# A change to a kernel

A Trainium2 kernel in raw Bass. Each change is traced through the code before it is run; then its result is given, and at the end why.

## The inputs

From the reference program:

~~~python
D_MODEL = 1024
BATCH = 1
SEQ = 256
DEPTH = 2
GRID_W = 64
CTX_LEN = 256
D_FF = ((8 * D_MODEL // 3 + 255) // 256) * 256
HALF_STEP = 0.5
N_MOD = 9
RMS_EPS = 1e-6
NEG_INF = -1e30
CONV_CH = D_MODEL // 4
CONV_K = 3
POOL_CH = D_MODEL // 4
POOL_WINDOWS = (2, 4, 8, 16)
POOL_GROUP = POOL_CH // 4
NA_HEAD_DIM = 64
NA_CH = D_MODEL // 2
NA_HEADS = NA_CH // NA_HEAD_DIM
NA_KH_MAX = 8
NA_KW = 16
NA_QC = 16
NA_KB = NA_QC + NA_KW - 1
D_MIX = CONV_CH + POOL_CH + NA_CH
OFF_B = CONV_CH
OFF_C = 2 * CONV_CH
OFF_P = 3 * CONV_CH
OFF_Q = 3 * CONV_CH + POOL_CH
OFF_K = OFF_Q + NA_CH
OFF_V = OFF_K + NA_CH
D_IN = OFF_V + NA_CH
HEAD_DIM = 64
SWA_Q_HEADS = 8
SWA_KV_HEADS = 2
SWA_WINDOW = 128
SB_HEADS = 8
SB_Q_BLOCK = 128
MOBA_HEADS = 8
MOBA_BLOCK = 256
MOBA_TOPK = 3
MOBA_Q_CHUNK = 16
BRANCH_WIDTH = 512
N_BRANCHES = 3
D_FF_2 = 2816
CONV_WIDTH = 3
ROPE_THETA = 10000.0
D_IN_2 = sum(IN_SIZES)
_drawn_inputs = setup_inputs
def setup_inputs(seed=0):
    out = dict(first_inputs(seed))
    for name, value in second_inputs(seed + 1).items():
        if name != "x":
            out[name + "_2"] = value
    return out
def setup_inputs(seed=0):
    import zlib
    import numpy as np
    out = dict(_drawn_inputs(seed))
    spreads = {}
    factors = {'b_mod': 2.696,
     'norm_g': 3.592,
     'rpb': 8.0,
     'norm_mix_2': 3.762,
     'sinks_2': 7.261,
     'norm_ffn_2': 2.798,
     'conv_b_2': 5.707,
     'norm_final_2': 2.822}
    for name, (base, spread) in spreads.items():
        noise = np.random.default_rng([zlib.crc32(name.encode()), seed]).standard_normal(out[name].shape)
        drawn = base * np.exp(spread * noise) if base else spread * noise
        out[name] = __import__('jax').numpy.asarray(drawn.astype(out[name].dtype))
    for name, factor in factors.items():
        out[name] = (out[name] * factor).astype(out[name].dtype)
    return out
~~~

## The kernel

This version passes the check below. Parts that the changes do not touch are left out, as marked.

~~~python
import concourse.bass as bass
from concourse import mybir
from contextlib import ExitStack
import numpy as np
F32 = mybir.dt.float32
F32R = mybir.dt.float32r
ALU = mybir.AluOpType
ACT = mybir.ActivationFunctionType
AX = mybir.AxisListType
P = 128
D = 1024
KD = D // P
S = 256
DEPTH = 2
DFF = 2816
FT = DFF // P
# ... lines 17 to 21 left out
N_IN = 20
N_QKV = 30
# ... lines 24 to 29 stand in the diff
Y_JOINT = 3
SLOTS = 4
AHEAD = 3
# ... lines 33 to 39 left out
def constant_table():
# ... lines 41 to 70 left out
    at, cols = 0, {}
# ... lines 72 to 79 left out
        self.kind, self.n, self.k, self.width, self.source, self.start = kind, n, k, width, source, start
        self.more = more
# ... lines 82 to 84 left out
def build_program(nc, x, c, ctx, c_ctx, w_mod, b_mod, norm_g, ffn_w_in, ffn_w_out, w_in, conv_w, pool_w,
                  pool_scale, rpb, w_out, final_g, norm_mix_2, w_in_2, b_gate_2, sinks_2, w_branch_2,
                  w_out_2, norm_ffn_2, w_up_2, conv_w_2, conv_b_2, w_down_2, norm_final_2, consts, out):
    K = 1024
    base = 17 * K
    region = {}
    at = base
    for name, size in (("x", 16 * K), ("h", 32 * K), ("g", 40 * K), ("raw", 16 * K), ("hi", 16 * K), ("lo", 16 * K),
                       ("mod", 16 * K), ("bias", 12 * K), ("vt", 9 * K + 256), ("scr", 16 * K)):
        region[name] = at
        at += size
    top = [at]
    def fixed(name, shape, dt, offset):
        return nc.alloc_sbuf_tensor_at(name, shape, dt, offset=offset)
# ... lines 99 to 102 left out
    X = fixed("X", [P, KD, 512], F32, region["x"])
# ... lines 104 to 107 left out
    U = fixed("U", [P, N_IN, 512], F32, region["g"])
# ... lines 109 to 120 left out
    quad_first = [fixed("quad_first0", [P, KD, QUAD], F32, region["h"]), fixed("quad_first1", [P, KD, QUAD], F32, region["h"] + 16 * K),
                  fixed("quad_first2", [P, KD, QUAD], F32, region["g"] + 24 * K)]
    X2 = fixed("X2", [P, KD, S], F32, region["x"] + 24 * K)
    gates = fixed("gates", [P, N_GATE, S], F32, region["x"])
    H2_hi = fixed("H2_hi", [P, KD, S], F32R, region["x"] + 32 * K)
    H2_lo = fixed("H2_lo", [P, KD, S], F32R, region["x"] + 40 * K)
    U2 = fixed("U2", [P, N_QKV, S], F32, region["g"])
    merged = fixed("merged", [P, KD, S], F32, region["g"] + 30 * K)
    T2 = fixed("T2", [P, KD, S], F32, region["g"] + 30 * K)
# ... lines 130 to 135 stand in the diff
    O_hi = fixed("O_hi", [P, 12, S], F32R, region["mod"])
    O_lo = fixed("O_lo", [P, 12, S], F32R, region["mod"] + 12 * K)
    tokens_out = fixed("tokens_out", [P, 2, D], F32, region["g"] + 16 * K)
    raw = fixed("raw", [P, SLOTS, 1024], F32, region["raw"])
    w_hi = fixed("w_hi", [P, SLOTS, 1024], F32R, region["hi"])
    w_lo = fixed("w_lo", [P, SLOTS, 1024], F32R, region["lo"])
    vt = fixed("vt", [P, 9 * S], F32, region["vt"])
    probs = fixed("probs", [P, 2, 2, 512], F32, region["scr"])
    probs_t = fixed("probs_t", [P, 2, 2, 512], F32, region["scr"] + 8 * K)
# ... lines 145 to 203 left out
    def vec(name, index, n=1):
        i = vec_at[name] + index
        return vecs[:, bass.ds(i, n)] if not isinstance(i, int) else vecs[:, i:i + n]
# ... lines 207 to 210 left out
    psum = nc.alloc_psum_tensor("psum", [P, 8, 512], F32)
    bank = [psum[:, b, :] for b in range(8)]
    STAT = bank[4]
# ... lines 214 to 216 left out
    def sem(name):
        return nc.alloc_semaphore(name)
# ... lines 219 to 228 left out
    hi_done = sem("hi_done")
    lo_done = sem("lo_done")
    acc_done = sem("acc_done")
    acc_free = sem("acc_free")
# ... lines 233 to 257 left out
    rstd_spread = sem("rstd_spread")
# ... lines 259 to 263 left out
    rs_copied = sem("rs_copied")
    half_done = sem("half_done")
    half_free = sem("half_free")
    n_mul = sem("n_mul")
    h_hi_done = sem("h_hi_done")
# ... lines 269 to 300 left out
    mix_pool = sem("mix_pool")
    mix_split = sem("mix_split")
# ... lines 303 to 308 stand in the diff
    final_mul = sem("final_mul")
    final_gain = sem("final_gain")
# ... lines 311 to 315 left out
    units = [0]
# ... lines 317 to 323 left out
        ph = Phase(kind, n, k, width, source, units[0], **more)
        ph.g0 = hidden[0]
        ph.gm0 = hidden[0] - GLU_TILES
        ph.h0 = splits[0] - KD
# ... lines 328 to 331 left out
        if kind in ("glu", "conv_glu"):
            hidden[0] += n // 2
        ph.two = width == S and (kind == "glu" or kind == "residual" and more.get("moving") == "g" and not more["stats"])
        ph.p0, ph.c0 = parts[0], copies[0]
# ... lines 336 to 339 left out
        before = [p for what, p in plan if what == "gemm"][-1:]
        ph.pend = before[0].quad0 + before[0].n // 4 - 1 if before and before[0].quads else None
# ... lines 342 to 353 left out
        ph.after_store = kind == "store" and bool(plan) and plan[-1][0] == "gemm" and plan[-1][1].kind == "store"
# ... lines 355 to 370 left out
    def norm(kind, **more):
        nm = dict(kind=kind, r=n_norm[0], h0=splits[0], a0=affines[0], x0=raws[0], rs0=rs_count[0],
                  sq0=sets["sq"], add0=sets["add"], set0=sets["set"], root0=sets["root"], half0=sets["half"], **more)
# ... lines 374 to 389 left out
        else:
            splits[0] += KD
            affines[0] += KD
            if kind in ("plain", "double"):
                raws[0] += KD
# ... lines 395 to 400 stand in the diff
        plan.append(("norm", nm))
        n_norm[0] += 1
# ... lines 403 to 422 left out
            gemm("glu" if conv_layer is None else "conv_glu", 2 * tiles, KD, width,
                 pair_source(w1, third), pair=True, layer=conv_layer, third=third, quads=quads_at.get(("glu", third)))
# ... lines 425 to 429 left out
    for layer in range(DEPTH):
# ... lines 431 to 451 left out
        fill = gemm("fill", 12, KD, width, tile_source(w_in[layer], tiles), moving="h", dst="U", tiles=tiles,
# ... lines 453 to 463 left out
    for layer in range(DEPTH):
        norm("double" if layer == 0 else "plain", gain=("norm_mix", layer * KD))
        gemm("store", SWA_TILES, KD, S, plain_source(w_in_2[layer]), moving="h", dst="U2", f0=0)
        fill = gemm("fill", N_QKV - SWA_TILES + N_GATE, KD, S, plain_source(w_in_2[layer], SWA_TILES * P), moving="h", dst="U2",
# ... lines 468 to 476 left out
        ffn(S, w_up_2[layer], w_down_2[layer], None, True, conv_layer=layer)
# ... lines 478 to 497 left out
    def add_job(at, j, start, weights, turn, values):
        at(start, "scores", j)
        at(start + weights, "weights", j)
        at(start + turn, "turn", j)
        at(start + values, "values", j)
        if j["what"] != "near" or j["qt"] == 1:
# ... lines 504 to 511 stand in the diff
        def at(tick, what, arg):
            ticks.setdefault(tick, []).append((what, arg))
        tick = 0
        last_of = {}
        for q in range(at_["fill"].n):
            parts = at_["fill"].more["widths"][q] // S
            for part in range(parts):
                at(tick, "unit", (q, part, parts))
                tick += 1
# ... lines 521 to 527 stand in the diff
        for pair in range(4):
            if two:
                jobs.append(new_job("ctx", pair, 0, layer))
            jobs += [new_job("near", pair, qt, layer) for qt in range(2)]
        for m, j in enumerate(jobs):
            if two:
# ... lines 534 to 541 stand in the diff
        steps = [("mix_step", k) for k in Y_ORDER]
        items = items[:last_turn] + [("conv_in", None), ("conv_out", None)] + steps[0:1] + [items[last_turn]] + steps[1:2] + \
            [("pooled", None)] + tail + items[last_value:] + steps[2:]
        at_["jobs"] = jobs
        return items
    def block2_items(at_):
        layer = at_["layer"]
        ticks = {}
        def at(tick, what, arg):
            ticks.setdefault(tick, []).append((what, arg))
        for q in range(at_["fill"].n):
            at(q, "unit", (q, 0, 1))
        for tick, tiles in ((0, (4,)), (1, (0, 1)), (2, (2, 3)), (17, (18, 19)), (20, (22, 23)), (24, (20, 21)), (26, (24, 25))):
            r = dict(tiles=tiles, r=counts["rope"])
# ... lines 556 to 559 left out
        for tick, j in ((4, 0), (12, 1), (14, 2), (25, 3), (28, 4)):
# ... lines 561 to 565 left out
        for pair in range(4):
# ... lines 567 to 569 left out
            at(12 + pair, "sb_scores", z)
            at(16 + pair // 2, "sb_log", z)
            at(19 + pair, "sb_remain", z)
            at(21 + pair, "sb_values", z)
            at(21 + pair, "sb_out", z)
        moba = [new_job("moba", pair, 0, layer) for pair in range(4)]
        for m, j in enumerate(moba):
            j["first"] = m == 0
            add_job(at, j, 25 + 4 * m, 2, 3, 4)
# ... lines 579 to 585 stand in the diff
        ph["bias0"] = counts["bias"]
        if ph["block"] == 1:
            counts["bias"] += 6
            ph["items"] = block1_items(ph)
        else:
            ph["items"] = block2_items(ph)
# ... lines 592 to 594 left out
        for what, arg in ph["items"]:
# ... lines 596 to 635 left out
    for kind, ph in plan:
# ... lines 637 to 656 left out
    def stored(at_, tile):
        ph = at_["fill"]
        tiles = ph.more["tiles"]
        return ph.start + (tiles.index(tile) + 1 if tile in tiles else 0)
# ... lines 661 to 663 left out
        what, hp = j["what"], j["pair"]
# ... lines 665 to 687 left out
    def spread_of(nm):
        return STAT[:, S:2 * S] if nm["kind"] == "double" else STAT[:, 0:S]
    def stat_width(nm):
        return 512 if nm["kind"] == "double" else nm.get("width", S)
    def moving_wait(ph, k):
        m = ph.more.get("moving", "h")
        if ph.kind == "branch" or m == "y":
            return None
        if m == "g":
            return g_lo_done, ph.more["hidden_end"] - ph.k + k + 1
        return h_lo_done, ph.h0 + k + 1
# ... lines 699 to 715 left out
        if ph.kind in ("glu",) or (m == "h" and ph.more.get("dst") == "U"):
# ... lines 717 to 727 left out
    def _(sp):
# ... lines 729 to 740 left out
        def load(ph, i, u):
            t = ph.start + u + ph.stride * i
            slot = (ph.start + u) % SLOTS
# ... lines 744 to 754 left out
        for kind, ph in plan:
# ... lines 756 to 785 left out
    def _(act):
        def split_ahead(ph, u, i):
            t = ph.start + u + AHEAD + ph.stride * i
            slot = (ph.start + u + AHEAD) % SLOTS
            if isinstance(t, int) and t >= total:
                return
            act.wait_ge(raw_in[slot], 16 * ((ph.start + u + AHEAD) // SLOTS + 1) + 16 // SLOTS * ph.stride * i)
            at_least(act, acc_done, t - 3)
            act.activation(w_hi[:, slot, :], raw[:, slot, :], ACT.Copy).then_inc(hi_done, 1)
# ... lines 795 to 808 left out
        def first_split(t):
            act.wait_ge(raw_in[t], 16)
            act.activation(w_hi[:, t, :], raw[:, t, :], ACT.Copy).then_inc(hi_done, 1)
# ... lines 812 to 834 left out
        def high_half(nm, s, k):
            seg = nm["seg"]
            act.wait_ge(n_mul, nm["a0"] + KD * s + k + 1)
            act.activation(H_hi[:, k, s * S:s * S + S], nm["tile"][:, k, :], ACT.Identity,
                           bias=modv[:, seg, 0, k, s:s + 1]).then_inc(h_hi_done, 1)
# ... lines 840 to 863 left out
        def act_gemm(ph):
            k = ph.kind
            squares = k == "residual" and ph.more["stats"]
            def square_after(f):
# ... lines 868 to 870 left out
                if "ends" in ph.more:
                    square(ph.more["norm_next"], f, src)
                    act.activation(T2[:, f, :], src, ACT.Copy, scale=vec("norm_final", f)).then_inc(final_gain, 1)
                    return
                square(ph.more["norm_next"], f, src, vec("final_g", f) if nm and nm["kind"] == "double" else None)
                if nm:
                    if nm["kind"] == "double":
                        act.wait_ge(gain_done, 1)
                    act.activation(XG_hi[:, f, :], src, ACT.Copy, scale=gain_of(nm, f)).then_inc(xg_hi, 1)
            width = ph.width
            if squares:
                act.activation(warm[:, ph.more["norm_next"]:ph.more["norm_next"] + 1], eps[:, 0:1], ACT.Sqrt)
            def step(i, first, last, n_units=ph.stride):
# ... lines 884 to 891 stand in the diff
                        square_after(4 * i + u - 1)
                    v = u
                    b = (ph.start + v) % 4
                    if k == "glu" and ph.two:
# ... lines 896 to 905 left out
                        act.activation(dst, bank[b][:, S:2 * S], ACT.Copy).then_inc(part_copied, 1)
                        for e in ((0, 1) if u == 3 else ()):
                            act.wait_ge(acc_free, step_end + 2 * e - 2)
                            act.activation(G_hi[:, 2 * i + e, 0:S], g32[:, e, 0:S], ACT.Copy).then_inc(g_hi_done, 1)
                    elif k == "glu":
# ... lines 911 to 915 left out
                        else:
                            act.wait_ge(acc_free, step_end + 2 * (v - 3))
                            act.activation(G_hi[:, 2 * i + v - 2, 0:width], g32[:, v - 2, 0:width],
                                           ACT.Copy).then_inc(g_hi_done, 1)
                    elif k == "conv_glu":
# ... lines 921 to 929 left out
                        if first and "raw_first" in ph.more:
                            act.wait_ge(rs_done, ph.more["raw_first"]["rs0"] + u + 1)
# ... lines 932 to 939 left out
                        act.activation(dst[:, u % 2, 0:S], bank[b][:, 0:S], ACT.Identity,
                                       scale=vec("conv_w_2", (layer * 3 + 2) * 2 * FT + f),
                                       bias=vec("conv_b_2", layer * 2 * FT + f)).then_inc(conv0_done, 1)
# ... lines 943 to 972 left out
        def act_norm_stats(nm):
# ... lines 974 to 977 left out
            if nm["kind"] == "first":
                act.wait_ge(tok_sq, 3)
                act.wait_ge(stat_done, 1)
                act.activation(rstd_tok[:, 0:4], row_sum[:, 0:4], ACT.Sqrt, scale=1.0 / D, bias=eps[:, 0:1]).then_inc(rms_done, 1)
# ... lines 982 to 984 left out
            act.wait_ge(stat_done, nm["set0"] + 1)
# ... lines 986 to 991 left out
        def act_norm(nm):
# ... lines 993 to 1006 left out
            if nm["kind"] == "first":
# ... lines 1008 to 1010 left out
                for k in range(KD):
                    act.wait_ge(n_mul, nm["a0"] + k + 1)
                    for s in range(2):
                        ins = act.activation(H_hi[:, k, s * S:s * S + S], T1[:, k, s * S:s * S + S], ACT.Identity,
                                             bias=modv[:, 0, 0, k, s:s + 1])
                    ins.then_inc(h_hi_done, 1)
                    if k == 1:
                        first_split(2)
            elif nm["kind"] == "mod":
                seg = nm["seg"]
                for k in range(KD):
                    act.wait_ge(n_mul, nm["a0"] + k + 1)
# ... lines 1023 to 1033 stand in the diff
            for j in range(2):
                act.activation(U[:, 4 + j, 0:w], U[:, j, 0:w], ACT.Copy,
                               scale=vec("conv_w", (layer * 3 + 1) * 2 + j)).then_inc(mix_act, 1)
        def act_pooled(mx):
            layer = mx["layer"]
            for s in range(mx["streams"]):
                act.wait_ge(mix_pe, mx["pe0"] + 2 * s + 2)
                for j in range(2):
                    act.activation(U[:, 6 + j, s * S:s * S + S], bank[4 + s][:, j * S:j * S + S], ACT.Copy,
                                   scale=vec("pool_scale", layer * 2 + j)).then_inc(mix_act, 1)
        def act_unit(at_, q, part, parts, split=True):
            ph = at_["fill"]
            if part == 0 and split:
                split_ahead(ph, q % 4, q // 4)
            if part == parts - 1:
                f = ph.more["tiles"][q]
# ... lines 1050 to 1055 stand in the diff
                    act.activation(U2[:, f, :], src, ACT.Copy).then_inc(acc_free, 1)
                else:
                    act.activation(gates[:, f - N_QKV, :], src, ACT.Identity,
                                   bias=vec("b_gate", at_["layer"] * N_GATE + f - N_QKV)).then_inc(acc_free, 1)
# ... lines 1060 to 1080 left out
        def act_turn(j):
# ... lines 1082 to 1085 left out
            act.activation(probs_t[:, n % 2, :, 0:w], turn2[:, :, 0:w], ACT.Copy).then_inc(pt_copy, 1)
# ... lines 1087 to 1092 left out
        def act_sb_log(z):
            j = z["pair"]
            act.wait_ge(sb_log, z["log0"] + 8 + j)
            act.activation(sb_e[j][:, :, :], sb_e[j][:, :, :], ACT.Ln, bias=ones[:, 0:1]).then_inc(sb_log, 1)
# ... lines 1097 to 1134 left out
        for kind, ph in plan:
# ... lines 1136 to 1146 left out
    def _(dve):
        def split_ahead(ph, u, i):
            t = ph.start + u + AHEAD + ph.stride * i
            slot = (ph.start + u + AHEAD) % SLOTS
            if isinstance(t, int) and t >= total:
                return
            dve.wait_ge(hi_done, t + 1)
            dve.tensor_tensor(w_lo[:, slot, :], raw[:, slot, :], w_hi[:, slot, :].bitcast(F32),
                              ALU.subtract).then_inc(lo_done, 1)
# ... lines 1156 to 1170 left out
            dve.tensor_tensor(gain2[:, :], vec("final_g", 0, KD), vec("norm_mix", 0, KD), ALU.mult).then_inc(gain_done, 1)
# ... lines 1172 to 1218 left out
        def first_split(t):
            dve.wait_ge(hi_done, t + 1)
            dve.tensor_tensor(w_lo[:, t, :], raw[:, t, :], w_hi[:, t, :].bitcast(F32), ALU.subtract).then_inc(lo_done, 1)
# ... lines 1222 to 1235 left out
        def first_norm(nm):
# ... lines 1237 to 1241 left out
            dve.wait_ge(rstd_spread, 1)
            for k in range(KD):
# ... lines 1244 to 1247 left out
                for s in range(2):
                    cols = slice(s * S, s * S + S)
                    ins = dve.scalar_tensor_tensor(T1[:, k, cols], X[:, k, cols], modv[:, 0, 1, k, s:s + 1], STAT[:, cols],
                                                   ALU.mult, ALU.mult)
# ... lines 1252 to 1263 stand in the diff
                for s in range(2):
                    cols = slice(s * S, s * S + S)
# ... lines 1266 to 1268 left out
                if k == 2:
                    first_split(2)
# ... lines 1271 to 1291 left out
        def spread_raw(ph, u):
# ... lines 1293 to 1295 left out
            dve.tensor_tensor(o, o, spread_copy[:, :], ALU.mult).then_inc(rs_done, 1)
# ... lines 1297 to 1304 left out
        def evict_half(ph, nm, s, u):
# ... lines 1306 to 1311 left out
            dve.scalar_tensor_tensor(X[:, f, cols], o[:, cols], modv[:, ph.more["seg"], 2, f, s:s + 1], X[:, f, cols],
                                     ALU.mult, ALU.add).then_inc(half_free if s == 0 else acc_free, 1)
# ... lines 1314 to 1365 left out
        def scaled_raw(ph, u):
            t = ph.start + u
            dve.wait_ge(acc_done, t + 1)
            dve.tensor_tensor(U2[:, ph.more["f0"] + u, :], bank[t % 4][:, 0:S], spread_copy[:, :], ALU.mult).then_inc(acc_free, 1)
        def dve_gemm(ph):
            k, width = ph.kind, ph.width
            nm_first = ph.more.get("raw_first")
            if nm_first:
                dve.wait_ge(rs_copied, nm_first["x0"] // KD + 1)
            if k == "residual":
                dve.wait_ge(acc_free, ph.start)
                if m_of(ph) == "merged":
                    dve.wait_ge(final_mul, KD)
                if ph.more["seg"] is not None:
                    dve.wait_ge(mod_ready, 2 * ph.more["seg"] + 2)
            def step(i, first, last, n_units=ph.stride):
                raw = first and nm_first is not None
                if raw and k == "conv_glu":
                    spread_raw(ph, 2)
                for u in range(n_units):
# ... lines 1386 to 1388 left out
                    if quad_now(ph, i, first) is not None:
                        early = first and k == "residual"
# ... lines 1391 to 1397 stand in the diff
                    if k == "glu" and ph.two:
                        dst = (sil if v < 2 else g32)[:, v % 2, 0:S]
                        dve.wait_ge(part_copied, ph.c0 + 4 * i + v + 1)
                        dve.tensor_tensor(dst, bank[b][:, 0:S], dst, ALU.add).then_inc(parts_added, 1)
                        if v >= 2:
                            dve.wait_ge(parts_added, ph.p0 + 4 * i + v + 1)
                            dve.wait_ge(silu_done, ph.g0 + 2 * i + v - 1)
                            dve.tensor_tensor(dst, dst, sil[:, v - 2, 0:S], ALU.mult).then_inc(acc_free, 2)
                    elif k == "glu":
                        if v >= 2:
# ... lines 1408 to 1411 left out
                            dve.tensor_tensor(g32[:, v - 2, 0:width], bank[b][:, 0:width], sil[:, v - 2, 0:width],
                                              ALU.mult).then_inc(acc_free, 2)
                    elif k == "conv_glu":
# ... lines 1415 to 1421 left out
                        dve.scalar_tensor_tensor(dst[:, 1:S], bank[b][:, 0:S - 1],
                                                 vec("conv_w_2", (layer * 3 + 1) * 2 * FT + f), dst[:, 1:S],
                                                 ALU.mult, ALU.add).then_inc(conv1_done, 1)
                        dve.wait_ge(conv1_done, m + 1)
                        dve.scalar_tensor_tensor(dst[:, 2:S], bank[b][:, 0:S - 2],
                                                 vec("conv_w_2", layer * 3 * 2 * FT + f), dst[:, 2:S],
                                                 ALU.mult, ALU.add).then_inc(acc_free, 1)
# ... lines 1429 to 1433 left out
                    elif k == "residual":
                        f = 4 * i + u
                        dve.wait_ge(acc_done, t + 1)
                        if ph.two and ph.more["seg"] is None:
                            dve.tensor_tensor(X2[:, f, :], bank[b][:, S:2 * S], X2[:, f, :], ALU.add).then_inc(parts_added, 1)
                            dve.wait_ge(parts_added, ph.p0 + f + 1)
                        elif ph.two:
                            dve.scalar_tensor_tensor(X[:, f, 0:S], bank[b][:, S:2 * S], modv[:, ph.more["seg"], 2, f, 0:1],
                                                     X[:, f, 0:S], ALU.mult, ALU.add).then_inc(parts_added, 1)
                            dve.wait_ge(parts_added, ph.p0 + f + 1)
                        if ph.more["seg"] is None:
                            dve.tensor_tensor(X2[:, f, :], bank[b][:, 0:S], X2[:, f, :], ALU.add).then_inc(acc_free, 1)
# ... lines 1446 to 1495 left out
        def dve_norm_stats(nm):
# ... lines 1497 to 1503 left out
            if nm["kind"] == "double":
                dve.wait_ge(stat_done, nm["set0"] + 1)
                dve.tensor_scalar(rstd_tok[:, 2:4], STAT[:, 0:2], EPS, None, ALU.mult).then_inc(rstd_done, 1)
                dve.wait_ge(rstd_done, nm["root0"] + 1)
                dve.tensor_tensor(rstd_tok[:, 2:4], rstd_tok[:, 2:4], STAT[:, 2:4], ALU.add).then_inc(stat_mixed, 1)
            dve.wait_ge(rms_done, nm["set0"] + 1)
# ... lines 1510 to 1512 left out
            dve.wait_ge(rstd_done, nm["root0"] + (2 if nm["kind"] == "double" else 1))
# ... lines 1514 to 1516 left out
        def dve_norm(nm):
# ... lines 1518 to 1532 left out
            if kind == "final":
                dve.wait_ge(rstd_done, nm["root0"] + 1)
                for fh in range(2):
                    dve.wait_ge(final_t, 2)
                    dve.tensor_scalar(tokens_out[:, 0, fh * 512:fh * 512 + 512], bank[4 + fh][:, :], rstd_tok[:, 0:1], None,
                                      ALU.mult).then_inc(final_copy, 1)
                return
            dve.wait_ge(rstd_spread, nm["set0"] + 1)
            if kind == "mod":
                dve.wait_ge(mod_ready, 2 * nm["seg"] + 1)
                seg = nm["seg"]
                for k in range(KD + 2):
                    if k < KD:
                        dve.scalar_tensor_tensor(T1[:, k, 0:S], X[:, k, 0:S], modv[:, seg, 1, k, 0:1], STAT[:, 0:S],
                                                 ALU.mult, ALU.mult).then_inc(n_mul, 1)
                    if k >= 2:
                        dve.wait_ge(h_hi_done, nm["h0"] + k - 1)
                        dve.scalar_tensor_tensor(H_lo[:, k - 2, 0:S], T1[:, k - 2, 0:S], modv[:, seg, 0, k - 2, 0:1],
                                                 H_hi[:, k - 2, 0:S].bitcast(F32), ALU.add, ALU.subtract).then_inc(h_lo_done, 1)
            else:
                dve.tensor_copy(spread_copy[:, :], spread_of(nm)).then_inc(rs_copied, 1)
                for k in range(KD):
                    if k == 4 and nm["next"].kind == "conv_glu":
                        dve.wait_ge(rs_copied, nm["x0"] // KD + 1)
                        spread_raw(nm["next"], 0)
                        spread_raw(nm["next"], 1)
                    if k == 6 and nm["next"].kind == "store":
# ... lines 1560 to 1571 stand in the diff
            dve.wait_ge(acc_free, mx["unit_of"][5])
            dve.tensor_tensor(U[:, 0:2, 0:w], U[:, 4:6, 0:w], U[:, 0:2, 0:w], ALU.mult).then_inc(mix_dve, 1)
            for j in range(2):
# ... lines 1575 to 1577 left out
                dve.scalar_tensor_tensor(y[:, :, 1:S], z[:, :, 0:S - 1], vec("conv_w", layer * 6 + j), y[:, :, 1:S],
                                         ALU.mult, ALU.add).then_inc(mix_dve, 1)
                dve.wait_ge(mix_dve, d0 + 2 * j + 2)
                dve.scalar_tensor_tensor(y[:, :, 0:S - 1], z[:, :, 1:S], vec("conv_w", layer * 6 + 4 + j), y[:, :, 0:S - 1],
                                         ALU.mult, ALU.add).then_inc(mix_dve, 1)
        def dve_conv_out(mx):
# ... lines 1584 to 1587 left out
            dve.tensor_tensor(y, y, U[:, 2:4, 0:w], ALU.mult).then_inc(mix_dve, 1)
# ... lines 1589 to 1609 left out
            w = P * (4 if at_["block"] == 1 else 2 * len(vt_tiles(at_, j)))
# ... lines 1611 to 1619 left out
        def dve_rope_add(at_, r):
            w, t0 = len(r["tiles"]), r["tiles"][0]
# ... lines 1622 to 1704 left out
            dve.scalar_tensor_tensor(sb_z[:, z["pair"], :, :], score2[:, :, 0:384], SCALE, mask, ALU.mult, ALU.add) \
# ... lines 1706 to 1717 left out
        def dve_attend(at_):
            for what, arg in at_["items"]:
                if what == "unit":
# ... lines 1721 to 1726 stand in the diff
                    dve_scores(at_, arg)
                elif what == "weights":
# ... lines 1729 to 1731 left out
                elif what == "bias":
# ... lines 1733 to 1756 left out
        for kind, ph in plan:
            if kind == "tokens":
                dve_tokens()
                dve_gains()
            elif kind == "mod_read":
# ... lines 1762 to 1769 stand in the diff
                dve_norm(ph)
            elif kind == "attend":
                dve_attend(ph)
    @blk.gpsimd
    def _(pool):
# ... lines 1775 to 1865 left out
        def pool_rope(r):
            w, t0 = len(r["tiles"]), r["tiles"][0]
# ... lines 1868 to 1870 left out
        def pool_norm(nm):
# ... lines 1872 to 1876 left out
            elif kind in ("plain", "double"):
                for k in range(KD):
                    pool.wait_ge(h_hi_done, nm["h0"] + k + 1)
                    pool.tensor_tensor(H2_lo[:, k, :], T2[:, k, :], H2_hi[:, k, :].bitcast(F32), ALU.subtract).then_inc(h_lo_done, 1)
        for kind, ph in plan:
# ... lines 1882 to 1899 left out
    def _(pe):
# ... lines 1901 to 1917 left out
                pe_vectors(tile)
        pe.wait_ge(s_ident, 16)
# ... lines 1920 to 1925 stand in the diff
                ins = pe.matmul(bank[5][32 * j:32 * j + 32, :], c_pad[:, 4 * half + j, :], weights[:, j, :],
                                start=half == 0, stop=half == 1)
            ins.then_inc(quad_pe, 1)
        def pe_ring_quad(q):
# ... lines 1930 to 1935 stand in the diff
            for u in range(4):
                ins = pe.transpose(bank[7][:, u * P:u * P + P], mod_rows[:, u * P:u * P + P], ident)
            ins.then_inc(quad_turned, 1)
        def pe_quads():
            pe.wait_ge(c_ready, 1)
            pe.wait_ge(init_copy, n_row_tiles + 8)
            for q in range(START_QUADS):
                if q < 3:
# ... lines 1944 to 1952 stand in the diff
            return product(o[:, 0:ph.width], slot, k, xh, xl, start, stop)
        def two_part(ph, b, k):
            both = H_both if ph.kind == "glu" else G_both if ph.more["seg"] is not None else G2_both
            wh, wl = (w[:, b, k * P:k * P + P] for w in (w_hi, w_lo))
# ... lines 1957 to 1966 left out
        def residual_halves(ph):
            nm, kk = ph.more["halves"], ph.k
            for s in range(2):
                cols = slice(s * S, s * S + S)
                for u in range(4):
                    t, b = ph.start + 4 + u, (ph.start + u) % 4
                    if s == 0:
                        pe.wait_ge(lo_done, t + 1)
# ... lines 1975 to 1988 left out
        def step_halved(ph):
# ... lines 1990 to 1995 left out
            def weights_of(u):
                pe.wait_ge(lo_done, ph.start + u + 1)
# ... lines 1998 to 2051 left out
        def raw_units(ph, n, nm):
# ... lines 2053 to 2056 left out
            for v in range(n):
                pe.wait_ge(lo_done, ph.start + v + 1)
# ... lines 2059 to 2072 left out
        def pe_gemm(ph):
# ... lines 2074 to 2077 left out
            def step(i, first, last, n_units=ph.stride):
                raw = ph.more.get("raw_first") if first or ph.kind == "store" else None
# ... lines 2080 to 2085 left out
                for u in range(n_units):
# ... lines 2087 to 2097 left out
                    if joint and u == 0:
# ... lines 2099 to 2102 left out
                            order = [(v, k) for v in range(joint) for k in range(kk - 2)] + \
                                    [(v, k) for k in range(kk - 2, kk) for v in range(joint)]
# ... lines 2105 to 2114 stand in the diff
                            wh, wl = (w[:, (b + v) % 4, k * P:k * P + P] for w in (w_hi, w_lo))
                            o = bank[(b + v) % 4][:, 0:width]
                            if ph.two:
                                ins = two_part(ph, (b + v) % 4, k)
# ... lines 2119 to 2124 stand in the diff
                        continue
                    if u < joint:
# ... lines 2127 to 2129 left out
                    pe.wait_ge(lo_done, t + 1)
# ... lines 2131 to 2151 left out
                    else:
                        for k in range(kk):
                            if v == 0 and (first and moving_wait(ph, k) or after_raw(ph, i)):
                                pe.wait_ge(*moving_wait(ph, k))
# ... lines 2156 to 2191 left out
        def pe_stats(nm):
            width = stat_width(nm)
            stat = stat_of(nm)
            if nm["kind"] == "final":
                pe.wait_ge(acc_free, total - 3)
            elif spread_read:
                pe.wait_ge(*spread_read[-1])
            pe.wait_ge(sq_added, nm["add0"] + KD - 2)
            for tb in range(width // P):
                pe.matmul(stat[:, tb:tb + 1], sq_sum[:, tb * P:tb * P + P], ones[:, 0:1], start=tb == 0, stop=False)
            pe.wait_ge(sq_done, nm["sq0"] + KD)
            for tb in range(width // P):
                ins = pe.matmul(stat[:, tb:tb + 1], sq[:, 1, tb * P:tb * P + P], ones[:, 0:1], start=False,
                                stop=tb == width // P - 1)
            ins.then_inc(stat_done, 1)
# ... lines 2207 to 2214 left out
        def pe_spread(nm):
            width = stat_width(nm)
            pe.wait_ge(diag_done, nm["set0"] + 1)
            pe.matmul(STAT[:, 0:width], ones[:, :], rstd_diag[:, 0:width // P, :], start=True, stop=True) \
              .then_inc(rstd_spread, 1)
            if nm["kind"] in ("mod", "first"):
                spread_read.append((n_mul, nm["a0"] + KD))
            elif nm["kind"] != "final":
                spread_read.append((acc_free, nm["next"].start + 4))
        def pe_norm_stats(nm):
            if "next" not in nm:
                if nm["kind"] == "final":
                    for f in FINAL_LATE:
                        final_turn(f)
# ... lines 2229 to 2237 stand in the diff
            pe.wait_ge(exp_done, at_["jobs"][-1]["n"] + 1)
            for s in range(mx["streams"]):
# ... lines 2240 to 2243 left out
        def pe_mix_step(at_, k):
# ... lines 2245 to 2254 left out
            for v in range(Y_JOINT):
                b = (ph.start + v) % 4
                if first:
                    pe.wait_ge(lo_done, ph.start + v + 1)
# ... lines 2259 to 2261 left out
        def pe_unit(at_, q, part, parts):
            ph = at_["fill"]
            t = ph.start + q
            width = ph.more["widths"][q]
# ... lines 2266 to 2272 stand in the diff
                wh, wl = (w[:, t % SLOTS, k * P:k * P + P] for w in (w_hi, w_lo))
                o = bank[q % 2][:, 0:width]
# ... lines 2275 to 2279 left out
        def pe_turn_v(at_, j):
            src = U if at_["block"] == 1 else U2
            tiles = vt_tiles(at_, j)
            pe.wait_ge(acc_free, stored(at_, tiles[-1]))
# ... lines 2284 to 2290 left out
        def pe_rope(at_, r):
            w, t0 = len(r["tiles"]), r["tiles"][0]
            pe.wait_ge(acc_free, stored(at_, r["tiles"][-1]))
            at_least(pe, misc_read, at_["misc_at"]["r", r["r"]])
            pe.matmul(MISC[:, 0:w * S], rot, U2[:, t0:t0 + w, :], start=True, stop=True).then_inc(rope_pe, 1)
        def pe_scores(at_, j):
# ... lines 2297 to 2303 stand in the diff
            else:
                pe.wait_ge(rope_dve, max(at_["rope_at"][18 + pair], at_["rope_at"][22 + pair]))
# ... lines 2306 to 2361 left out
        def pe_sb_scores(at_, z):
            j = z["pair"]
            pe.wait_ge(acc_free, max(stored(at_, 6 + j), stored(at_, 10 + j)))
# ... lines 2365 to 2386 left out
        def pe_sb_values(at_, z):
# ... lines 2388 to 2392 left out
            for i, (v0, a, b, q0, q1) in enumerate((((1 + j) * S, 0, S, 0, S), ((1 + j) * S + P, S, 384, P, S))):
                for e in range(2):
                    ins = pe.matmul(o[HD * e:HD * e + HD, q0:q1], vt[:, v0 + HD * e:v0 + HD * e + HD], sb_z[:, j, e, a:b],
# ... lines 2396 to 2403 stand in the diff
                elif what == "turn_v":
                    pe_turn_v(at_, arg)
                elif what == "rope":
# ... lines 2407 to 2423 left out
        for kind, ph in plan:
# ... lines 2425 to 2454 left out
~~~

## The check

Each version is built for the chip and then run in the instruction-level simulator with its race detector on. The run must end, and the outputs must be finite and agree with the reference within bounds. A version can fail by a data race, a semaphore race, a deadlock, NaN or inf, wrong values, a read of memory that it has not written, or a refusal by the build. The simulator fills memory that was never written with NaN and refuses most reads of bytes that still belong to an earlier tile.

## Change 1, to the kernel above

~~~diff
--- before.py
+++ after.py
@@ -24,6 +24,7 @@
 N_GATE = 24
 SWA_TILES = 6
 SWA_FIRST = 3
+RENORM = 8
 Y_HI = (0, 1, 16, 17, 8, 9, 10, 11)
 Y_LO = (2, 3, 18, 19, 12, 13, 14, 15)
 Y_ORDER = (4, 5, 6, 0, 1, 2, 3, 7)
@@ -130,6 +131,7 @@
     T_half = [fixed("T_half0", [P, KD, S], F32, region["g"] + 32 * K), fixed("T_half1", [P, KD, S], F32, region["g"] + 8 * K)]
     XG_hi = fixed("XG_hi", [P, KD, S], F32R, region["mod"])
     XG_lo = fixed("XG_lo", [P, KD, S], F32R, region["mod"] + 8 * K)
+    renorm_spread = fixed("renorm_spread", [P, S], F32, region["bias"])
     spread_copy = fixed("spread_copy", [P, S], F32, region["bias"] + 10 * K)
     G2_both = fixed("G2_both", [P, 2, 8, S], F32R, region["g"])
     G2_hi, G2_lo = G2_both[:, 0, :, :], G2_both[:, 1, :, :]
@@ -303,6 +305,7 @@
     rope_pe = sem("rope_pe")
     rope_dve = sem("rope_dve")
     rope_pool = sem("rope_pool")
+    spread_kept = sem("spread_kept")
     gate_done = sem("gate_done")
     k_swap_done = sem("k_swap_done")
     merge_step = sem("merge_step")
@@ -395,6 +398,7 @@
                 rs_count[0] += 4 * (more["gain"][0] == "norm_ffn")
                 before = [ph for what, ph in plan if what == "gemm"][-1]
                 before.more["raw_split"] = nm
+        nm["t0"] = units[0]
         plan.append(("norm_stats", nm))
         if kind == "first":
             plan.append(("quads", None))
@@ -504,8 +508,10 @@
             at(start + values, "out", j)
     IN_TICK = ("values", "sb_values", "weights", "turn", "scores", "sb_scores", "sb_log", "sb_remain", "out", "sb_out",
                "rope_add", "swap", "rope", "turn_v", "bias", "conv_in", "conv_out", "sigmoid", "unit")
-    def ordered(ticks):
-        return [item for tick in sorted(ticks) for item in sorted(ticks[tick], key=lambda item: IN_TICK.index(item[0]))]
+    def ordered(ticks, out_early=False):
+        def rank(item):
+            return IN_TICK.index("values") + 0.5 if out_early and item[0] == "out" else IN_TICK.index(item[0])
+        return [item for tick in sorted(ticks) for item in sorted(ticks[tick], key=rank)]
     def block1_items(at_):
         two, layer = at_["streams"] == 2, at_["layer"]
         ticks = {}
@@ -521,7 +527,7 @@
             last_of[at_["fill"].more["tiles"][q]] = tick - 1
         end = tick
         for j in range(6):
-            at(j // 3, "bias", j)
+            at(j // 3 if two else 0, "bias", j)
         for j in range(4):
             at(3 + 2 * j, "turn_v", j)
         jobs = []
@@ -534,8 +540,8 @@
                 add_job(at, j, 2 * m, 1, 3, 4)
             else:
                 late = m < 7
-                add_job(at, j, 2 + 12 * m // 7, 1, 2 + late, 3 + late)
-        items = ordered(ticks)
+                add_job(at, j, 2 + 12 * m // 7 if m else 1, 1, 2 + late, 3 + late)
+        items = ordered(ticks, out_early=not two)
         last_turn = max(i for i, item in enumerate(items) if item[0] == "turn")
         last_value = max(i for i, item in enumerate(items) if item[0] == "values")
         tail = items[last_turn + 1:last_value]
@@ -579,7 +585,9 @@
         for i, tick in enumerate((42, 44, 48)):
             at(tick, "sigmoid", i)
         at_["jobs"], at_["sb"] = jobs + moba, sb
-        return ordered(ticks)
+        items = ordered(ticks)
+        assert [what for what, _ in items[:2]] == ["rope", "unit"]
+        return [items[1], items[0]] + items[2:]
     for kind, ph in plan:
         if kind != "attend":
             continue
@@ -884,8 +892,8 @@
                 for u in range(n_units):
                     t = ph.start + u + ph.stride * i
                     ahead = 0 if not first else 3 if "halved" in ph.more and width == S else \
-                        2 if "raw_first" in ph.more and k == "store" else \
-                        1 if "raw_first" in ph.more or "halved" in ph.more else 0
+                        3 if "raw_first" in ph.more and k == "store" else \
+                        2 if "raw_first" in ph.more else 1 if "halved" in ph.more else 0
                     if u >= ahead:
                         split_ahead(ph, u, i)
                     if squares and not (first and u == 0):
@@ -1023,11 +1031,16 @@
                     act.activation(H_hi[:, k, 0:S], T1[:, k, 0:S], ACT.Identity, bias=modv[:, seg, 0, k, 0:1]) \
                        .then_inc(h_hi_done, 1)
             elif nm["kind"] in ("plain", "double"):
+                if nm["kind"] == "double":
+                    act.wait_ge(rstd_spread, nm["set0"] + 1)
+                    act.activation(renorm_spread[:, :], STAT[:, 0:S], ACT.Copy).then_inc(spread_kept, 2)
                 for k in range(KD):
                     act.wait_ge(n_mul, nm["a0"] + k + 1)
                     act.activation(H2_hi[:, k, :], T2[:, k, :], ACT.Copy).then_inc(h_hi_done, 1)
                     if k == 2 and nm["next"].kind == "store":
                         split_ahead(nm["next"], 1, 0)
+                    if k == 5:
+                        split_ahead(nm["next"], 2 if nm["next"].kind == "store" else 1, 0)
         def act_conv(mx):
             layer, w = mx["layer"], mx["streams"] * S
             act.wait_ge(mix_dve, mx["dve0"] + 1)
@@ -1050,6 +1063,8 @@
                 width = ph.more["widths"][q]
                 src = bank[q % 2][:, 0:width]
                 act.wait_ge(acc_done, ph.start + q + 1)
+                if q == 0:
+                    act.wait_ge(acc_free, ph.start)
                 if at_["block"] == 1:
                     act.activation(U[:, f, 0:width], src, ACT.Copy).then_inc(acc_free, 1)
                 elif f < N_QKV:
@@ -1252,12 +1267,12 @@
                 ins.then_inc(n_mul, 1)
             first_split(0)
             quad_to_rows(3)
-            first_split(1)
             quad_sums(3, FIRST_QUADS[3])
             dve.wait_ge(quad_summed, 4)
             for s in range(2):
                 ins = dve.tensor_tensor(modv[:, 0, 0, :, s], modv[:, 0, 0, :, s], vec("b_mod", 0, KD), ALU.add)
             ins.then_inc(mod_ready, 1)
+            first_split(1)
             dve.wait_ge(mod_ready, 1)
             for k in range(KD):
                 dve.wait_ge(h_hi_done, k + 1)
@@ -1391,7 +1406,7 @@
                         for part in {0: (0, 1), 1: ()}.get(u, (u,)) if early else (u,):
                             quad_products(quad_now(ph, i, first), part)
                     narrow = first and "halved" in ph.more and width == S
-                    if u >= (3 if narrow else 2 if raw and k == "store" else 1 if first and (raw or "halved" in ph.more) else 0):
+                    if u >= (3 if narrow or raw and k == "store" else 2 if raw else 1 if first and "halved" in ph.more else 0):
                         split_ahead(ph, u, i)
                     v = u
                     b = (ph.start + v) % 4
@@ -1560,12 +1575,16 @@
                         dve.wait_ge(rs_copied, nm["x0"] // KD + 1)
                         scaled_raw(nm["next"], 0)
                         split_ahead(nm["next"], 1, 0)
+                        split_ahead(nm["next"], 2, 0)
                     src = X[:, k, 0:S] if kind == "double" else X2[:, k, :]
                     dve.scalar_tensor_tensor(T2[:, k, :], src, gain_of(nm, k), spread_of(nm), ALU.mult, ALU.mult).then_inc(n_mul, 1)
-        def dve_renorm():
-            for k in range(KD):
-                dve.scalar_tensor_tensor(X2[:, k, :], X[:, k, 0:S], vec("final_g", k), STAT[:, 0:S],
-                                         ALU.mult, ALU.mult).then_inc(final_mul, 1)
+                if nm["next"].kind == "conv_glu":
+                    split_ahead(nm["next"], 1, 0)
+        def dve_renorm(k):
+            if k == 0:
+                dve.wait_ge(spread_kept, 2)
+            dve.scalar_tensor_tensor(X2[:, k, :], X[:, k, 0:S], vec("final_g", k), renorm_spread[:, :],
+                                     ALU.mult, ALU.mult).then_inc(final_mul, 1)
         def dve_conv_in(mx):
             layer, streams = mx["layer"], mx["streams"]
             w, d0 = streams * S, mx["dve0"]
@@ -1721,6 +1740,8 @@
                     q, part, parts = arg
                     if at_["streams"] == 2 and (q, part) == (1, 0):
                         dve_turn_v(at_, 0)
+                    if at_["block"] == 2 and at_["layer"] == 0 and RENORM <= q < RENORM + KD:
+                        dve_renorm(q - RENORM)
                     if part == 0:
                         split_ahead(at_["fill"], q % 4, q // 4)
                 elif what == "scores":
@@ -1762,8 +1783,6 @@
                 dve_mod(*ph)
             elif kind == "gemm" and ph.kind != "fill":
                 dve_gemm(ph)
-                if "raw_first" in ph.more and ph.more["raw_first"]["kind"] == "double":
-                    dve_renorm()
             elif kind == "norm_stats":
                 dve_norm_stats(ph)
             elif kind == "norm":
@@ -1920,6 +1939,9 @@
         pe.wait_ge(memset_done, 3)
         pe.wait_ge(s_rows_first, 16 * first_pieces)
         pe_vectors(0)
+        def hold(slot, n):
+            for _ in range(n):
+                pe.matmul(bank[6], w_hi[:, slot, 0:P], w_hi[:, slot, 0:512], start=True, stop=True)
         def pe_quad(q, half, weights):
             at_least(pe, quad_rows, q)
             for j in range(4):
@@ -1930,6 +1952,7 @@
             for half in range(2):
                 pe.wait_ge(quad_in[half], 16 * (q - 2))
                 pe_quad(q, half, quad_ring[half])
+                hold(0, 3 if half == 0 else 5)
         def pe_quad_turn(q):
             pe.wait_ge(quad_rows, q + 1)
             at_least(pe, quad_summed, q)
@@ -1944,9 +1967,13 @@
                     for half in range(2):
                         pe.wait_ge(quad_first_in[q][half], 16)
                         pe_quad(q, half, quad_first[q][:, 4 * half:4 * half + 4, :])
+                    if q == 2:
+                        pe.wait_ge(hi_done, 1)
+                        hold(0, 9)
                 else:
                     pe_ring_quad(q)
                 pe_quad_turn(q)
+            hold(0, 10)
         spread_read = []
         def y_product(ph, o, slot, k, start, stop):
             xh, xl = U_r[:, Y_HI[k], 0:ph.width], U_r[:, Y_LO[k], 0:ph.width]
@@ -2105,10 +2132,13 @@
                         else:
                             at_least(pe, acc_free, ph.start - (1 if m == "merged" else 0))
                             order = [(v, k) for k in range(kk) for v in range(joint)]
+                        high = ph.kind == "glu" and m == "h" and not ph.two
                         for v, k in order:
                             if k == 0:
                                 pe.wait_ge(lo_done, t + v + 1)
-                            if v == 0:
+                            if v == 0 and high:
+                                pe.wait_ge(h_hi_done, ph.h0 + k + 1)
+                            elif v == 0:
                                 pe.wait_ge(*moving_wait(ph, k))
                             if m == "g" and v == 2 and k == 0:
                                 pe.wait_ge(acc_free, ph.start - 1)
@@ -2119,6 +2149,8 @@
                             else:
                                 pe.matmul(o, wh, xh[:, k, 0:width], start=k == 0, stop=False)
                                 pe.matmul(o, wl, xh[:, k, 0:width], start=False, stop=False)
+                                if v == 0 and high:
+                                    pe.wait_ge(*moving_wait(ph, k))
                                 ins = pe.matmul(o, wh, xl[:, k, 0:width], start=False, stop=k == kk - 1)
                             if k == kk - 1:
                                 ins.then_inc(acc_done, 1)
@@ -2229,9 +2261,14 @@
                     pe_stats(nm)
                     final_turn(KD - 1)
                     return
-                if nm["kind"] != "first":
-                    pe_stats(nm)
+                if nm["kind"] == "first":
+                    pe_spread(nm)
+                    return
+                pe_stats(nm)
+                pe.wait_ge(lo_done, nm["t0"] + 1)
+                hold(nm["t0"] % SLOTS, 5)
                 pe_spread(nm)
+                hold(nm["t0"] % SLOTS, 8)
         def pe_pooled(at_):
             mx = at_["mixed"]
             pe.wait_ge(s_small, 16 + 64 * (mx["layer"] + 1))
@@ -2266,7 +2303,7 @@
             xh, xl = (H_hi, H_lo) if at_["block"] == 1 else (H2_hi, H2_lo)
             if part == 0:
                 pe.wait_ge(lo_done, t + 1)
-                pe.wait_ge(acc_free, ph.start + max(q - 1, 0))
+                pe.wait_ge(acc_free, ph.start + (q - 1 if q > 0 else -3 if at_["block"] == 1 else -1))
             for k in range(KD // parts * part, KD // parts * (part + 1)):
                 if at_["block"] == 2 and q == 0:
                     pe.wait_ge(h_lo_done, at_["h0"] + k + 1)
@@ -2297,7 +2334,7 @@
             n, pair, what = j["n"], j["pair"], j["what"]
             at_least(pe, exp_done, n)
             if at_["block"] == 1:
-                pe.wait_ge(acc_free, stored(at_, 8 + pair))
+                pe.wait_ge(acc_free, at_["fill"].start - 3 + pair)
             elif what == "swa":
                 pe.wait_ge(rope_dve, max(at_["rope_at"][pair], at_["rope_at"][4]))
                 pe.wait_ge(k_swap_done, j["layer"] + 1)
@@ -2396,8 +2433,6 @@
                                     start=i == 0, stop=i == 1)
             ins.then_inc(pv_done, 1)
         def pe_attend(at_):
-            if at_["block"] == 2:
-                pe.wait_ge(acc_free, at_["fill"].start)
             for what, arg in at_["items"]:
                 if what == "unit":
                     pe_unit(at_, *arg)
~~~

### Trace

1. The hunks in order.
 - `RENORM = 8` is added. `renorm_spread` is [P,256] F32, 1 KiB at `region["bias"]`. `spread_kept` is a new semaphore. `nm["t0"] = units[0]` is recorded.
 - `ordered` can rank "out" right after "values". In one-stream block 1 all bias items move to tick 0 and job 0 starts at tick 1. Block 2 swaps its first two items.
 - `ahead` thresholds rise by one on ACT and DVE for raw gemms, with extra `split_ahead` calls in the norms (w_hi, w_lo, hi_done, lo_done).
 - ACT copies STAT[:, 0:S] for "double". ACT unit 0 waits acc_free.
 - DVE `first_split(1)` moves later. `dve_renorm` is spread over units 8..15.
 - PE gains `hold` into bank 6. The glu waits on h_hi_done before h_lo_done. `pe_unit`, `pe_scores` and `pe_attend` get looser waits.

2. Address of `renorm_spread`. mod is 16K and bias follows it. O_lo starts at mod+12K and is 12K long, so it covers bias-4K to bias+8K. The new buffer is therefore O_lo tile 4. Can tile 4 be written before the last read? Renorm reads run for q = 8..15, at ticks 8..15. With three branches of four tiles, tile 4 opens the second branch. `at(21 + pair, "sb_out", z)` puts the stick-breaking outputs at tick 21 or later, and moba jobs start at 25. If the branches are in the order of the constants, tile 4 is first written after tick 20, and the sb chain passes through DVE work issued after renorm. The lines placing each output in O_lo are left out. spread_copy at bias+10K and XG_lo, which ends at mod+16K, are both clear. The writer is ACT, under this name, and DVE waits `spread_kept, 2` before k = 0; the single increment is 2.

3. X now stays live until q = 15. `gates` [P,24,256] overlays X from byte 0. Gate tiles have f >= 30. Fill starts at tile 6, so f = 30 is q = 24 in natural order, which the ticks of rope tiles 18 and 22 agree with. PE unit 24 waits lo_done for a split that DVE issues at q = 21, behind all eight renorms. X2 is first needed by the residual, which keeps `dve.wait_ge(final_mul, KD)`. Eight increments are made in layer 0 only, so the count is unchanged. Closed.

4. STAT is bank 4. The new ACT read of STAT[:, 0:S] waits rstd_spread, and DVE reads STAT[:, S:2S] at the same time. Per the Trainium skill's PSUM page, two engines reading one bank and quadrant at once collide on the chip, reads against reads included. Whether the simulator's detector reports a pair of reads is not shown; both leave memory unchanged. This stays as a possible fault. For later PE writes to bank 4, the scores banks are reached at tick 3 at the earliest, after units whose acc_free increments come from ACT behind this copy. That side closes.

5. Split accounting for a raw store. ACT issues u=1 at k=2 and u=2 at k=5, then skips u<3. DVE issues u=1 and u=2 at k=6, then skips u<3. For u=2, t = start+5, ACT waits acc_done start+2, and slot (start+5)%4 is that of unit start+1, which is then finished. DVE waits hi_done start+6; ACT issues that after n_mul of k=5, which DVE has already issued when it reaches k=6. There is no cycle. For conv_glu, ACT issues u=1 at k=5 and DVE after the loop, and both then skip u<2. The halved case keeps 1 and the narrow case keeps 3. u=0 was already handled elsewhere in both versions. The counts agree.

6. `first_split(1)` on DVE still comes after slot 0 and before slot 2 (k==2 in the following loop). lo_done goes 1, 2, 3 in order. `mod_ready` does not depend on it. Closed.

7. `hold` in the norms. t0 is the next gemm's first unit. Its split was issued in the previous gemm's last three units, since AHEAD is 3, so `lo_done >= t0+1` can be met. Could ACT overwrite w_hi slot t0%4 during the second hold? That write is t0+4 and waits acc_done t0+1. If raw units run in `pe_gemm`, where `raw = ph.more.get("raw_first")` is read, acc_done t0+1 follows both holds in PE order, and the page on TensorE says matmuls complete in program order. The call of `raw_units` itself is left out. Bank 6 receives the dummies. The start quads name banks 5 and 7, and in the norm that holds, `pe_stats` and `pe_spread` name STAT. Attention's readers of its banks finish before the next norm through the data chain.

8. `hold` in the quads. PE waits hi_done 1 at q == 2 before reading slot 0. ACT's first split needs only raw_in[0], and its place in ACT's stream is left out; DVE takes split 0 before turning quad 3 into rows, so the printed design does not tie it to quad 3. Slot 0 is rewritten only after acc_done reaches 1, after the holds. `init_copy` was waited before the loop. If `pe_ring_quad` serves only start quads, slot 0 is stable; DVE's `quad_products` handles quads inside gemms, which supports that.

9. `pe_unit` at q=0. In block 1, acc_free >= start-3 means unit start-4 is freed. Preceding counts (8, 44, 8) are multiples of four, so that unit used bank 0 and the outstanding ones use banks 1, 2 and 3. In block 2, start-1 frees unit start-2. Layer 0 has start ≡ 2 mod 4, so unit start-2 is the bank 0 one, and the outstanding start-1 is in bank 1. With every count even, start-1 is always in an odd bank. q=1 waits for start, before bank 1. Closed.

10. Can ACT's unit 0 increment satisfy a wait meant for DVE's store increments? `act.wait_ge(acc_free, ph.start)` at q == 0 precedes it, so acc_free stays ordered. PE has issued all store units by then, so there is no cycle.

11. `pe_scores` in block 1 waits start-3+pair. Fill holds 12 of 20 tiles, the store 8. Stored in the order 8..15, unit index 4+pair is K tile 12+pair, freed at start-8+4+pair+1 = start-3+pair, and the Q tiles come earlier. The number matches exactly. The scores banks are 4 and 5, since `pe_pooled` waits exp_done before writing `bank[4 + s]`, so the outstanding banks 1..3 are not touched.

12. The removed wait in `pe_attend`: the first item is now unit 0 with its own wait, and rope on tile 4 waits `stored(at_, 4)`, which is ph.start as the tile is not in fill. The assert fits the rank order at tick 0: "rope" then "unit", with "rope_add" and "swap" placed elsewhere.

13. One-stream ticks. Job 0 has scores 1, weights 2, turn 4, values 5; turn_v(0) is at 3. Job 1 starts at 3 and job 7 at 14. At tick 16, values of job 6 come before turn of job 7, and job 6 has qt 0, so it has no "out". Job 7's values and out at tick 17 stay in `items[last_value:]`. Every out follows its values. Bias at tick 0 precedes weights at tick 2. Closed.

14. The glu `high` path: wh·xh and wl·xh need only H_hi tile k, waited by `h_hi_done, ph.h0 + k + 1`. wh·xl follows the h_lo wait inside v == 0, and later v at the same k come after it in PE order. Closed.

15. Weighing. No certain fault was met. The riskiest access is `renorm_spread` inside O_lo, closed by the tick 21 of "sb_out" against the last renorm at tick 15. What remains are the parallel bank 4 reads and the hidden placement of raw units and ACT's first split. The forecast is a pass.

Verdict before the run: it passes the check (chance of passing: 77 in 100).

### Result

The version failed with a data race.

~~~text
PsumBankConflict: PSUM bank conflict (core 0): Activation READ(psum) and the earlier DVE READ(psum) both use PSUM bank 4, partitions 0-31, and nothing orders them: the earlier instruction is DVE instruction #1919 and engine Activation is only synchronized with DVE instructions through #1912.
Prior Instruction I-10600 : DVE TensorScalarPtr out=[dt.float32@T2_75_set+1280:[[2048, 128], [1, 256]]] in=[dt.float32@X_49_set+2560:[[4096, 128], [1, 256]], dt.float32@gain2_108_set+5:[[8, 128], [1, 1]], dt.float32@psum_set+2304:[[4096, 128], [1, 256]]] op0=AluOpType.mult reverse0=False op1=AluOpType.mult reverse1=False apply_transpose=False is_tensor_scalar_addr=False is_scalar_tensor_tensor=True is_tensor_tensor_scan=False negate_second_output=False  update:S[n_mul]++1
Current Instruction I-4333 : ACT Activation out=[dt.float32@renorm_spread_80_set:[[256, 128], [1, 256]]] in=[dt.float32@psum_set+2048:[[4096, 128], [1, 256]], 0, 1, 0] func=ActivationFunctionType.Copy  update:S[spread_kept]+=2
~~~

## Trying a fix

Step 4 found this: psum+2048 is ACT's `STAT[:, 0:S]`, psum+2304 DVE's `STAT[:, S:2 * S]` at k = 5 (gain2+5), both bank 4. The rstd_spread wait orders neither reader. DVE making the copy before its first n_mul increment orders every bank 4 read.

~~~diff
--- before.py
+++ after.py
@@ -1032,7 +1032,4 @@
                        .then_inc(h_hi_done, 1)
             elif nm["kind"] in ("plain", "double"):
-                if nm["kind"] == "double":
-                    act.wait_ge(rstd_spread, nm["set0"] + 1)
-                    act.activation(renorm_spread[:, :], STAT[:, 0:S], ACT.Copy).then_inc(spread_kept, 2)
                 for k in range(KD):
                     act.wait_ge(n_mul, nm["a0"] + k + 1)
@@ -1567,4 +1564,6 @@
             else:
                 dve.tensor_copy(spread_copy[:, :], spread_of(nm)).then_inc(rs_copied, 1)
+                if kind == "double":
+                    dve.tensor_copy(renorm_spread[:, :], STAT[:, 0:S]).then_inc(spread_kept, 2)
                 for k in range(KD):
                     if k == 4 and nm["next"].kind == "conv_glu":
~~~

Both STAT halves are now read by DVE alone, in queue order, and later bank 4 writers follow through n_mul and the split. `spread_kept` still reaches 2 before renorm, and no space is added. DVE now writes the start of the bias region, whose earlier users should be long finished. The main risk is a second fault hidden behind this one: the holds in bank 6, the looser acc_free waits, or the reuse of O_lo tile 4. Chance of passing: 77 in 100.

The patched version passed the check.

The run confirms that the reported pair is gone and no hidden fault shows; the patched version was not run on a chip. The patch cures the fault and keeps `renorm_spread` and the spread-out renorm. It moves the copy from ACT to DVE. The `rstd_spread` wait does order each reader after PE's write; what it does not do is order one reader against the other. Placing the ACT copy after its k loop, behind the last `n_mul` wait, would order this pair too. That the bias region's earlier users have finished rests on left-out lines.

## Why change 1 failed

The deciding rule is in the message and in the Trainium skill's PSUM page: two engines in one bank and quadrant need an order, even for two reads of disjoint columns. Before the change `dve_renorm` read `STAT[:, 0:S]` itself, so DVE's own queue ordered both halves. `spread_kept` orders only the renorm's later SBUF read.

A chip would be harmed whenever the reads overlap: the page measured ScalarE-read with VectorE-read raising `PSUM_COLLISION` on 20 of 20 executes, with readers mostly getting wrong data. This kernel on a chip was not run.

The trace in hindsight. Step 4 reached the exact pair and recalled that reads against reads collide. It then left it as "a possible fault" because "both leave memory unchanged", and step 15 called that no certain fault. Unchanged memory is not the test: the same page says colliding readers mostly get wrong data.

The missing order was printed. ACT and DVE wait for the same value, `nm["set0"] + 1`, and DVE then issues nine reads of bank 4: the `spread_copy` copy and eight products. No printed wait in ACT before its copy covers any of them. Lines 993 to 1006 of `act_norm` are left out, but the message shows that they hold no such wait for the product it names: ACT is synchronized with DVE only through #1912, and the k = 5 product is #1919.

Step 2's address stands: `region["bias"]` is mod+16K, 4 KiB into `O_lo`, so tile 4. The recounts in steps 3, 5, 9, 11 and 13 also agree with the code. Step 15's "riskiest access" was misplaced: the patched version keeps `renorm_spread` at that address and passes. The danger lay in the read of bank 4.

To carry over. When a change gives a second engine any access to a PSUM bank and quadrant that another engine also accesses, look for an order between the two accesses, by a direct wait or through a chain of waits. That both engines wait for the same semaphore value gives none. Disjoint columns and read-only use do not excuse a missing order within one bank and quadrant.
